# A change to a kernel

A Trainium2 kernel in raw Bass. Each change is traced through the code before it is run; then its result is given, and at the end why.

## The inputs

From the reference program:

~~~python
D_MODEL = 2048
BATCH = 1
SEQ = 256
DEPTH = 1
CHUNK = 64
Q_BLOCK = 128
N_MEM = 256
EPS = 1e-6
MLA_HEADS = 16
Q_LORA_RANK = 512
KV_LORA_RANK = 512
QK_NOPE_DIM = 128
QK_ROPE_DIM = 64
V_HEAD_DIM = 128
ROPE_BASE = 10000.0
MLA_WIDTH = MLA_HEADS * V_HEAD_DIM
MLSTM_HEADS = 8
MLSTM_QK_DIM = 128
MLSTM_V_DIM = 256
MLSTM_CONV = 4
MLSTM_QK_WIDTH = MLSTM_HEADS * MLSTM_QK_DIM
MLSTM_V_WIDTH = MLSTM_HEADS * MLSTM_V_DIM
CROSS_HEADS = 4
CROSS_HEAD_DIM = 128
CROSS_WIDTH = CROSS_HEADS * CROSS_HEAD_DIM
D_FF = 5632
FFN_CONV = 3
IN_SPLITS = (Q_LORA_RANK, KV_LORA_RANK, QK_ROPE_DIM,
             MLSTM_QK_WIDTH, MLSTM_QK_WIDTH, MLSTM_V_WIDTH, MLSTM_HEADS, MLSTM_HEADS, MLSTM_V_WIDTH,
             D_MODEL, D_MODEL)
IN_WIDTH = (Q_LORA_RANK + KV_LORA_RANK + QK_ROPE_DIM + 2 * MLSTM_QK_WIDTH + MLSTM_V_WIDTH
            + 2 * MLSTM_HEADS + MLSTM_V_WIDTH + 2 * D_MODEL)
kernel_name = "hybrid_mla_mlstm_gated_streaming_layer"
~~~

The reference program's inputs, by name, type and shape:

~~~text
x: float32 [1, 256, 2048]
mem: float32 [1, 256, 2048]
positions: int32 [1, 256]
g_mix: float32 [1, 2048]
w_in: float32 [1, 2048, 11344]
g_qa: float32 [1, 512]
w_qb: float32 [1, 512, 3072]
g_kva: float32 [1, 512]
w_kvb: float32 [1, 512, 4096]
g_qn_nope: float32 [1, 128]
g_qn_pe: float32 [1, 64]
g_kn_nope: float32 [1, 128]
g_kn_pe: float32 [1, 64]
conv_qk: float32 [1, 4, 2048]
b_if: float32 [1, 16]
g_hnorm: float32 [1, 8, 256]
p_a: float32 [1, 2048, 2048]
p_b: float32 [1, 2048, 2048]
w_out: float32 [1, 2048, 2048]
g_cross: float32 [1, 2048]
g_mem: float32 [1, 2048]
wq_c: float32 [1, 2048, 512]
wk_c: float32 [1, 2048, 512]
wv_c: float32 [1, 2048, 512]
g_cq: float32 [1, 128]
g_ck: float32 [1, 128]
wo_c: float32 [1, 512, 2048]
g_ffn: float32 [1, 2048]
w_up: float32 [1, 2048, 11264]
conv_ffn: float32 [1, 3, 11264]
b_conv_ffn: float32 [1, 11264]
w_down: float32 [1, 5632, 2048]
~~~

## The kernel

This version passes the check below. Parts that the changes do not touch are left out, as marked.

~~~python
import math
import numpy as np
from contextlib import ExitStack
import concourse.bass as bass
from concourse import mybir
F32 = mybir.dt.float32
F32R = mybir.dt.float32r
BF16 = mybir.dt.bfloat16
I32 = mybir.dt.int32
ALU = mybir.AluOpType
ACT = mybir.ActivationFunctionType
AX_X = mybir.AxisListType.X
P = 128
D = 2048
T = 256
TT = T // P
KC = D // P
HALF_ROOT = math.sqrt(0.5)
EPS = 1e-6
LORA = 512
LC = LORA // P
MLA_HEADS = 16
PAIRS = MLA_HEADS // 2
NOPE, ROPE = 128, 64
# ... lines 25 to 31 left out
FC = D_FF // P
CHUNK = 64
BLK = 512
NBLK = D // BLK
KPB = KC // 2
SLOTS = 4
N_NARROW = 2
G_QA = 0
G_NARROW = G_QA + KPB
G_KV = G_NARROW + N_NARROW
G_QK = G_KV + KPB
G_MLA = G_QK + KPB
MLA_PER = 2 + 2 + KPB
# ... lines 45 to 56 left out
DOWN_PER = 8
DOWN_ITER = FC * 2 // DOWN_PER
# ... lines 59 to 65 stand in the diff
    COLS[_name] = _at
    _at += _n
NCOLS = _at
class Pos:
    def __init__(self, base, j=0, per=0):
        self.base, self.j, self.per = base, j, per
    def n(self, c):
        return self.base + c if self.per == 0 else self.per * self.j + (self.base + c)
    def slot(self, c):
# ... lines 75 to 82 stand in the diff
            return ctx.enter_context(nc.sbuf_tensor(name, shape, dt))
        made = {}
        def sem(name):
            if name not in made:
                made[name] = ctx.enter_context(nc.semaphore(name))
            return made[name]
# ... lines 89 to 95 left out
            return res
        cols = sb("cols", [P, NCOLS])
# ... lines 98 to 104 stand in the diff
        a_tok = sb("a_tok", [P, TT, 8])
        e_tok = sb("e_tok", [P, TT, 8])
        w_raw = sb("w_raw", [P, SLOTS, 1024])
        w_hi = sb("w_hi", [P, SLOTS, 1024], F32R)
        w_lo = sb("w_lo", [P, SLOTS, 1024], F32R)
# ... lines 110 to 118 left out
        y_a, y_b, qa_t, kv_t, mem_t = rb["y_a"], rb["y_b"], rb["qa_t"], rb["kv_t"], rb["mem_t"]
        mem_tok, mem_n, ck, cv, cq, c_sq, c_p, c_pt, h_ff = (
            rb[n] for n in ("mem_tok", "mem_n", "ck", "cv", "cq", "c_sq", "c_p", "c_pt", "h_ff"))
        DV1 = ML_DV + 1
# ... lines 123 to 129 stand in the diff
             ("kpe", [P, 2, T], F32), ("ncm", [8, T], F32), ("cos_g", [P, TT, ROPE], F32),
             ("sin_g", [P, TT, ROPE], F32),
             ("gq", [P, 2, T], F32), ("gk", [P, 2, T], F32), ("gp", [P, T], F32),
             ("q_tok", [P, TT, 2, P], F32), ("k_tok", [P, TT, 2, P], F32),
             ("pe_n", [P, TT, 2, ROPE], F32), ("pe_tok", [P, TT, 2, ROPE], F32), ("pe_b", [P, TT, 2, ROPE], F32),
# ... lines 135 to 141 stand in the diff
             ("mg", [P, TT, BLK], F32)],
            [("x_pad", [P, 4096], F32), ("yc", [P, 4, 2, T], F32R), ("x_pad2", [P, 2048], F32),
             ("x_tok", [P, TT, D], F32), ("x_sq", [P, TT, BLK], F32)],
# ... lines 145 to 153 stand in the diff
                            "x_tok", "ua", "ub", "xa", "xb", "h_st", "r_diag", "r_bc"))
# ... lines 155 to 162 stand in the diff
            return a.rearrange("p t (h d) -> p t h d", h=2)
        ps = ctx.enter_context(nc.psum_tensor("ps", [P, 8, BLK], F32))
        GEMM, ATT = 0, 4
        STORES = [(half, t, n) for half in range(2) for t in range(TT) for n in range(2)]
        landed = [sem(f"landed{i}") for i in range(SLOTS)]
        hi_made, lo_made, w_used = sem("hi_made"), sem("lo_made"), sem("w_used")
        def col(name, i=0, rows=slice(0, P)):
            c = COLS[name] + i
            return cols[rows, c:c + 1]
# ... lines 172 to 180 left out
        def qk_bank(i):
            return GEMM + 2 * (i % 2)
# ... lines 183 to 202 stand in the diff
                sp.dma_start(w_raw[:, g % SLOTS, :], stream[g]).then_inc(landed[g % SLOTS], 16)
            for i, (half, t, n) in enumerate(STORES):
                c0 = (2 * half + n) * BLK
                sp.wait_ge(sem("out_made"), i + 1)
                sp.dma_start(out[t * P:(t + 1) * P, c0:c0 + BLK], x_tok[:, t, c0:c0 + BLK]
                             ).then_inc(sem("stored"), 16)
# ... lines 209 to 219 stand in the diff
            for t in range(TT):
                pool.dma_start(mem_tok[:, t, :], mem[t * P:(t + 1) * P, :]).then_inc(sem(f"mem_landed{t}"), 16)
            pool.wait_ge(sem("mg_lo"), 2 * NBLK)
            for t in range(TT):
# ... lines 224 to 233 stand in the diff
                        b_hi, b_lo = (w[:, s, k * BLK:(k + 1) * BLK] for w in (w_hi, w_lo))
                        o = ps[:, banks + t, :]
                        pe.matmul(o, a_hi, b_hi, start=(kc == 0), stop=False)
                        pe.matmul(o, a_hi, b_lo, start=False, stop=False)
                        mm = pe.matmul(o, a_lo, b_hi, start=False, stop=(kc == last_kc))
                mm.then_inc(w_used, 1)
# ... lines 240 to 275 left out
            def transposed_pair(n, src, i):
                if i >= 4:
                    pe.wait_ge(sem("norm_lo"), KC * n + 2 * (i - 3))
                for k in range(2):
                    for t in range(TT):
                        kc = 2 * i + k
                        mm = pe.transpose(ps[:, ATT + i % 4, k * T + t * P:k * T + (t + 1) * P],
                                          src[:, t, kc * P:(kc + 1) * P], ident)
                mm.then_inc(sem("norm_T"), 1)
            def normed(n):
# ... lines 286 to 310 stand in the diff
                for k in range(8):
# ... lines 312 to 317 stand in the diff
                    if i == 1 and b == 0:
                        pe.wait_ge(sem("lat_lo"), LC)
                    for k in range(2):
                        for t in range(TT):
                            kc = 2 * b + k
                            mm = pe.transpose(ps[:, ATT + 2 + b, k * T + t * P:k * T + (t + 1) * P],
                                              lat_tok[:, i, t, kc * P:(kc + 1) * P], ident)
# ... lines 325 to 330 stand in the diff
                    pe.wait_ge(sem("kpg_made"), 1)
                    pe.matmul(ps[0:ROPE, ATT + 1, T:2 * T], rot[0:ROPE, 0:ROPE], kpx[:, 1, :], start=True, stop=True,
                              skip_group_check=True).then_inc(sem("kp_rot"), 1)
                if c == 4:
                    latent_T(0)
            for c in range(KPB):
# ... lines 337 to 345 left out
                if c == 2:
                    pe.wait_ge(sem("rope_g"), 2)
                    for i in range(2):
                        for t in range(TT):
                            at = (2 * i + t) * ROPE
# ... lines 351 to 356 left out
            def mla_pass(pos, it, filler):
# ... lines 358 to 426 left out
                for h in range(2):
                    o = ps[:, A3, h * T:(h + 1) * T]
                    pe.matmul(o, v_pair[:, 0, h, :], prt[:, h, 0:T], start=(h == 0), stop=False,
                              skip_group_check=True)
# ... lines 431 to 438 left out
            def mlstm_pass(pos, j, bank):
# ... lines 440 to 442 left out
                for i in range(2):
                    q_all = qk[:, bass.ds(2 * j + i, 1), :]
                    q_late = qk[:, bass.ds(2 * j + i, 1), P:T]
                    pe.matmul(ps[:, ATT + i, 0:T], k_st[:, i, 0:P], q_all, start=True, stop=True,
                              skip_group_check=True)
                    mm = pe.matmul(ps[:, ATT + i, T:T + P], k_st[:, i, P:T], q_late, start=True, stop=True,
# ... lines 449 to 455 stand in the diff
                pe.wait_ge(sem("ml_p"), 2 * j + 2)
                for i in range(2):
                    v0, v1 = (v_aug[:, t, bass.ds(2 * j + i, 1), :] for t in range(TT))
# ... lines 459 to 541 left out
                pe.wait_ge(sem("norm_lo"), KC + max(KC - 4, 2 * (c + 1)))
# ... lines 543 to 606 left out
                        pe.wait_ge(sem("r_diag"), 2 * TT)
# ... lines 608 to 640 left out
        def _(act):
            def split(pos, c):
                if pos.per == 0 and pos.base + c + SLOTS >= G_END:
                    return
                s = pos.slot(c)
                act.wait_ge(landed[s], pos.landed(c + SLOTS))
                act.wait_ge(w_used, pos.n(c) + 1)
                act.activation(w_hi[:, s, :], w_raw[:, s, :], ACT.Copy).then_inc(hi_made, 1)
            def norm_begin(n, src, scratch, ready):
                for t in range(TT):
                    act.wait_ge(*ready[t])
                    act.activation(scratch[:, t, :], src[:, t, :], ACT.Square, accum_out=tiny[:, t:t + 1]
                                   ).then_inc(sem("norm_ss"), 1)
                norm_scale(n, src, scratch)
            def norm_scale(n, src, scratch):
# ... lines 656 to 666 stand in the diff
                                   scale=col(gain, kc)).then_inc(sem("norm_hi"), 1)
            def block_hi(pre, n, bank, gain):
                for b in range(2):
                    act.wait_ge(sem(pre + "_T"), 2 * n + b + 1)
                    for k in range(2):
                        kc = 4 * n + 2 * b + k
                        act.activation(u[:, kc, 0, :], ps[:, bank + b, k * T:(k + 1) * T], ACT.Copy,
                                       scale=col(gain, kc)).then_inc(sem(pre + "_hi"), 1)
            def block_squares(pre, n, at):
                cols_n = slice(n * BLK, (n + 1) * BLK)
                for t in range(TT):
# ... lines 678 to 682 left out
                    act.activation(x_sq[:, t, :], x_tok[:, t, cols_n], ACT.Square,
                                   accum_out=tiny[:, at + NBLK * t + n:at + NBLK * t + n + 1]
# ... lines 685 to 712 stand in the diff
                                   accum_out=tiny[:, 8 + 2 * i + t:9 + 2 * i + t]).then_inc(sem("lat_ss"), 1)
                act.wait_ge(sem("lat_mv"), i + 1)
                act.activation(tiny[:, 16 + 2 * i:18 + 2 * i], tiny[:, 12 + 2 * i:14 + 2 * i], ACT.Sqrt
# ... lines 716 to 718 left out
                for t in range(TT):
                    act.activation(lat_tok[:, i, t, :], ps[:, bank + t, :], ACT.Copy,
                                   scale=tiny[:, 20 + 2 * i + t:21 + 2 * i + t]).then_inc(sem("lat_n"), 1)
            def latent_hi(i, dst, gain):
                for b in range(2):
                    act.wait_ge(sem("lat_T"), 2 * i + b + 1)
                    for k in range(2):
                        kc = 2 * b + k
                        act.activation(dst[:, kc, 0, :], ps[:, ATT + 2 + b, k * T:(k + 1) * T], ACT.Copy,
                                       scale=col(gain, kc)).then_inc(sem("lat_hi"), 1)
# ... lines 729 to 737 stand in the diff
            act.activation(kpx[:, 2, :], gp[0:ROPE, :], ACT.Copy).then_inc(sem("kpx_made"), 1)
            act.activation(kpx[:, 0, :], gp[0:ROPE, :], ACT.Square).then_inc(sem("kpx_made"), 1)
            act.activation(zi8[:], gp[64:72, :], ACT.Copy).then_inc(sem("z8"), 1)
            act.activation(zf8[:], gp[96:104, :], ACT.Copy).then_inc(sem("z8"), 1)
            for c in range(KPB):
                split(pos, G_KV + c)
                if c == 0:
                    act.wait_ge(sem("f_made"), 1)
                    act.activation(g8a[:], zf8[:], ACT.Abs).then_inc(sem("ls_act"), 1)
                    act.wait_ge(sem("ls_act"), 1)
                    act.activation(g8b[:], g8a[:], ACT.Exp, scale=-1.0).then_inc(sem("ls_act"), 1)
# ... lines 749 to 761 left out
            for c in range(KPB):
# ... lines 763 to 767 left out
                if c == 3:
                    act.wait_ge(sem("rope_T"), 1)
                    for i, dst in enumerate((cos_g, sin_g)):
                        act.activation(dst[:], ps[:, ATT + 1, 2 * i * ROPE:2 * (i + 1) * ROPE].rearrange(
                            "p (t d) -> p t d", t=TT), ACT.Copy).then_inc(sem("tables"), 1)
                if c == 4:
                    latent_hi(1, kv_t, "g_kva")
            def conv_first(i):
                act.wait_ge(sem("z_made"), i + 1)
# ... lines 777 to 783 stand in the diff
                act.activation(prt[:], ps[:, ATT:ATT + 2, 0:384], ACT.Square).then_inc(sem("sqq_made"), 1)
                act.preload_act_table_set("natural_log_exp_and_others")
# ... lines 786 to 790 left out
                act.activation(y[:, :, 0:4], y[:, :, 0:4], ACT.Exp, scale=-0.5).then_inc(sem("rms_y"), 1)
                split(pos, 3)
                act.activation(pr[:, :, 0:T], ps[:, ATT + 2:ATT + 4, 0:T], ACT.Square).then_inc(sem("sqk_made"), 1)
                act.activation(v_pair[:], heads(ps[:, ATT + 2:ATT + 4, T:2 * T]), ACT.Copy).then_inc(sem("v_made"), 1)
# ... lines 795 to 797 left out
                act.activation(y[:, :, 4:6], y[:, :, 4:6], ACT.Exp, scale=-0.5).then_inc(sem("rms_y"), 1)
                split(pos, 4)
# ... lines 800 to 805 stand in the diff
                split(pos, 7)
                scores = (ATT + 3, ATT + 1)
                act.wait_ge(sem("neg_max"), it + 1)
                for h in range(2):
                    for t in range(TT):
                        n = 2 * h + t
                        act.activation(pr[:, h, t * P:t * P + (t + 1) * P],
                                       ps[:, scores[h], t * P:t * P + (t + 1) * P], ACT.Exp,
                                       bias=tiny[:, 28 + n:29 + n], scale=MLA_SCALE,
                                       accum_out=tiny[:, 32 + n:33 + n]).then_inc(sem("p_exp"), 1)
# ... lines 816 to 818 left out
                act.activation(prt[:, 1, :], ps[:, ATT + 2, 0:384], ACT.Copy).then_inc(sem("pt_1"), 1)
# ... lines 820 to 825 left out
                if filler == "v":
                    for t in range(TT):
                        act.activation(v_aug[:, t, bass.ds(2 * (it - 3), 2), 0:ML_DV],
                                       ps[:, GEMM + t, :].rearrange("p (h d) -> p h d", h=2), ACT.Copy,
                                       scale=r_x0[:, t:t + 1])
                act.wait_ge(sem("attended"), it + 1)
# ... lines 832 to 843 stand in the diff
                    act.activation(sig[:, t, :], ps[:, bank + t, :], ACT.Sigmoid, scale=r_x0[:, t:t + 1]).then_inc(sem("sig_made"), 1)
            act.wait_ge(sem("attended"), PAIRS)
# ... lines 846 to 852 left out
            def mlstm_pass(pos, j, bank):
# ... lines 854 to 877 left out
                for i in range(2):
                    act.wait_ge(sem("yb_T"), 2 * j + (i + 1))
                    for half in range(2):
                        n = 2 * i + half
                        act.activation(y_b[:, bass.ds(4 * j + n, 1), 0, :],
                                       ps[:, ATT + 2 + i, half * T:(half + 1) * T], ACT.Copy,
                                       scale=dcol("g_hnorm", 4 * j + n)).then_inc(sem("yb_hi"), 1)
# ... lines 885 to 1062 left out
        def _(dve):
            TTo, TS, STT = dve.tensor_tensor, dve.tensor_scalar, dve.scalar_tensor_tensor
            steps = 0
            def step(ins):
                nonlocal steps
                steps += 1
                ins.then_inc(sem("dve_step"), 1)
                dve.wait_ge(sem("dve_step"), steps)
            def split(pos, c):
                if pos.per == 0 and pos.base + c + SLOTS >= G_END:
                    return
                s = pos.slot(c)
# ... lines 1075 to 1081 stand in the diff
                dve.wait_ge(sem("norm_r"), n + 1)
                TS(scratch[:, 0, :], src[:, 0, :], tiny[:, 6:7], None, ALU.mult).then_inc(sem("norm_xn0"), 1)
            def norm_pair(n, dst, gain, i):
                dve.wait_ge(sem("norm_hi"), KC * n + 2 * i + 2)
                for k in range(2):
                    kc = 2 * i + k
                    STT(dst[:, kc, 1, :], ps[:, ATT + i % 4, k * T:(k + 1) * T], col(gain, kc),
                        dst[:, kc, 0, :].bitcast(F32), ALU.mult, ALU.subtract).then_inc(sem("norm_lo"), 1)
            def block_lo(pre, n, bank, gain):
                for b in range(2):
                    dve.wait_ge(sem(pre + "_hi"), 4 * n + 2 * b + 2)
                    for k in range(2):
                        kc = 4 * n + 2 * b + k
                        STT(u[:, kc, 1, :], ps[:, bank + b, k * T:(k + 1) * T], col(gain, kc),
# ... lines 1096 to 1147 stand in the diff
                    ).then_inc(sem("lat_mv"), 1)
                dve.wait_ge(sem("lat_rt"), i + 1)
                dve.reciprocal(tiny[:, 20 + 2 * i:22 + 2 * i], tiny[:, 16 + 2 * i:18 + 2 * i]
                               ).then_inc(sem("lat_r"), 1)
            def latent_lo(i, dst, gain):
                for b in range(2):
                    dve.wait_ge(sem("lat_hi"), 4 * i + 2 * b + 2)
                    for k in range(2):
# ... lines 1156 to 1166 stand in the diff
            dve.wait_ge(sem("kpx_made"), 2)
            TS(kpx[:, 1, :], kpx[:, 2, :], col("g_kn_pe", 0, slice(0, ROPE)), None, ALU.mult
               ).then_inc(sem("kpg_made"), 1)
            dve.wait_ge(sem("z8"), 2)
            TS(zf8[:], zf8[:], col("b_f", 0, slice(0, 8)), None, ALU.add).then_inc(sem("f_made"), 1)
            TS(zi8[:], zi8[:], col("b_i", 0, slice(0, 8)), None, ALU.add)
            for c in range(KPB):
                split(pos, G_KV + c)
                if c == 0:
                    dve.wait_ge(sem("ls_act"), 2)
                    TS(g8b[:], g8b[:], 1.0, None, ALU.add).then_inc(sem("e_plus"), 1)
# ... lines 1178 to 1229 left out
            def mla_pass(pos, it, taps=None):
# ... lines 1231 to 1292 left out
                for h in range(2):
                    for t in range(TT):
                        k = 2 * h + t
                        ins = TS(pr[:, h, t * P:t * P + (t + 1) * P], pr[:, h, t * P:t * P + (t + 1) * P],
# ... lines 1297 to 1314 left out
                TTo(y_a[:, pair_rows(it), 1, :], ps[:, ATT + 3, :].rearrange("p (h t) -> p h t", h=2),
                    y_a[:, pair_rows(it), 0, :].bitcast(F32), ALU.subtract).then_inc(sem("ya_lo"), 1)
# ... lines 1317 to 1324 left out
            dve.wait_ge(sem("attended"), PAIRS)
            def stage_m(j):
# ... lines 1327 to 1333 stand in the diff
                dve.wait_ge(sem("ml_scored"), j + 1)
                for i in range(2):
                    TS(w_ml[:, i, 0:T], ps[:, ATT + 2, i * T:(i + 1) * T],
                       a_tok[:, 0, bass.ds(2 * j + i, 1)], 0.0, ALU.add, ALU.min).then_inc(sem("ml_arg"), 1)
                    TS(w_ml[:, i, T:T + P], ps[:, ATT + 2, i * T + P:(i + 1) * T],
                       a_tok[:, 1, bass.ds(2 * j + i, 1)], 0.0, ALU.add, ALU.min).then_inc(sem("ml_arg"), 1)
                split(pos, 1)
                for i in range(2):
                    dve.wait_ge(sem("ml_w"), 2 * j + (i + 1))
                    for d in (0, T):
                        TTo(w_ml[:, i, d:d + P], w_ml[:, i, d:d + P], tri, ALU.mult).then_inc(sem("ml_tri"), 1)
# ... lines 1345 to 1368 left out
                for i in range(2):
                    for t in range(TT):
                        k = 2 * i + t
                        STT(hn[:, i, t, :], hn[:, i, t, :], tiny[:, 52 + k:53 + k],
                            sig[:, t, i * ML_DV:(i + 1) * ML_DV], ALU.mult, ALU.mult).then_inc(sem("yb_tok"), 1)
# ... lines 1374 to 1378 left out
                for i in range(2):
                    dve.wait_ge(sem("yb_hi"), 4 * j + 2 * (i + 1))
                    for half in range(2):
                        k = 2 * i + half
                        STT(y_b[:, bass.ds(4 * j + k, 1), 1, :].rearrange("p o t -> p (o t)"),
# ... lines 1384 to 1389 stand in the diff
            def merge_pass(pos, it, last):
                for c in range(KPB):
                    split(pos, c)
                dve.wait_ge(sem("sig_made"), TT * (NBLK + 1) + TT * it)
                for t in range(TT):
                    TTo(mg_a[:, t, :], ps[:, GEMM + t, :], sig[:, t, :], ALU.mult).then_inc(sem("mga"), 1)
# ... lines 1396 to 1398 left out
                for t in range(TT):
                    TTo(mg[:, t, :], ps[:, ATT + t, :], sgb[:, t, :], ALU.mult).then_inc(sem("mgb_read"), 1)
# ... lines 1401 to 1523 left out
                       ).then_inc(sem("r_diag"), 1)
# ... lines 1525 to 1608 left out
def lay_out(i):
    f = np.float32
    w_in = np.asarray(i["w_in"])[0]
    at = np.cumsum([0, 512, 512, 64, 1024, 1024, 2048, 8, 8, 2048, 2048, 2048])
# ... lines 1613 to 1661 left out
    stream = np.concatenate(chunks)
    assert stream.shape[0] == G_END
# ... lines 1664 to 1670 stand in the diff
        put(name, np.asarray(i[name])[0].reshape(LC, P).T, LC)
    for name in ("g_qn_nope", "g_kn_nope", "g_cq", "g_ck"):
# ... lines 1673 to 1678 left out
    put("inv_freq", np.tile(inv.astype(f), 4))
# ... lines 1680 to 1687 left out
    mats = np.zeros((P, 5 * P), f)
# ... lines 1689 to 1694 left out
    mats[:, 2 * P:3 * P] = 1.0 / P
    for h in range(2):
# ... lines 1697 to 1703 stand in the diff
    import concourse.bacc as bacc
    from concourse.bass_utils import run_bass_kernel_spmd
# ... lines 1706 to 1715 left out
~~~

## The check

Each version is built for the chip and then run in the instruction-level simulator with its race detector on. The run must end, and the outputs must be finite and agree with the reference within bounds. A version can fail by a data race, a semaphore race, a deadlock, NaN or inf, wrong values, a read of memory that it has not written, or a refusal by the build. The simulator fills memory that was never written with NaN and refuses most reads of bytes that still belong to an earlier tile.

## Change 1, to the kernel above

~~~diff
--- before.py
+++ after.py
@@ -59,7 +59,7 @@
 G_END = G_DOWN + FC * 2
 COLS = {}
 _at = 0
-for _name, _n in (("g_mix", KC), ("g_mem", KC), ("g_cross", KC), ("g_ffn", KC), ("g_qa", LC), ("g_kva", LC),
+for _name, _n in (("g_mem", KC), ("g_cross", KC), ("g_ffn", KC), ("g_qa", LC), ("g_kva", LC),
                   ("g_hnorm", KC), ("g_qn_nope", 1), ("g_kn_nope", 1), ("g_qn_pe", 1), ("g_kn_pe", 1),
                   ("g_qn_swap", 1), ("g_cq", 1), ("g_ck", 1), ("inv_freq", 1), ("b_i", 1), ("b_f", 1),
                   ("conv_qk", 64), ("conv_ffn", 2 * FC * 4), ("eps", 1)):
@@ -75,8 +75,9 @@
         return (self.base + c) % SLOTS
     def landed(self, c):
         uses = (self.base + c) // SLOTS + 1
-        return 16 * uses if self.per == 0 else (16 * self.per // SLOTS) * self.j + 16 * uses
-def build(nc, x, mem, positions, cols_d, mats_d, stream, out):
+        halves = 16 if (self.base + c) % SLOTS == 0 else 32
+        return 16 * uses + halves if self.per == 0 else (16 * self.per // SLOTS) * self.j + (16 * uses + halves)
+def build(nc, x, x_t, mem, positions, cols_d, mats_d, stream, out):
     ctx = ExitStack()
     with ctx:
         def sb(name, shape, dt=F32):
@@ -98,7 +99,7 @@
         mats = sb("mats", [P, 5 * P])
         ident, rot = mats[:, 0:P], mats[:, P:2 * P]
         mean_nope, mean_pe, tri = mats[:, 2 * P:3 * P], mats[:, 3 * P:4 * P], mats[:, 4 * P:5 * P]
-        ones8 = sb("ones8", [8, P])
+        ones = sb("ones", [P, P])
         q_early = sb("q_early", [P, P], BF16)
         k_late = sb("k_late", [P, P], BF16)
         tiny = sb("tiny", [P, 64])
@@ -123,7 +124,7 @@
         zv_b = TT * ML_HEADS * DV1 * 4
         zz = region(
             "zz", 16448 + 16384 + 24 * 1024,
-            [("x0_sq", [P, TT, D], F32), ("x0_pad", [P, 16], F32), ("x0_tok", [P, TT, D], F32)],
+            [("x0_t", [P, KC + KC * T], F32)],
             [("zv_pad", [P, zv_b // 4], F32), ("lat_tok", [P, 2, TT, LORA], F32), ("kpx", [ROPE, 3, T], F32),
              ("zi8", [8, T], F32), ("zf8", [8, T], F32), ("g8a", [8, T], F32), ("g8b", [8, T], F32)],
             [("v_aug", [P, TT, ML_HEADS, DV1], F32), ("qk", [P, 16, T], F32),
@@ -135,7 +136,7 @@
              ("v_pair", [P, TT, 2, P], F32), ("pr", [P, 2, 384], F32), ("prt", [P, 2, 384], F32),
              ("r0_bc", [P, 1, T], F32)],
             [("mpad", [P, zv_b // 4 + 16 * T + 5 * T], F32),
-             ("sig", [P, TT, BLK], F32), ("k_st", [P, 2, T], F32), ("m_st", [8, 2, T], F32),
+             ("sig", [P, TT, BLK], F32), ("k_st", [P, 2, T], F32), ("m_st", [P, 2, T], F32),
              ("w_ml", [P, 2, 384], F32), ("hn", [P, 2, TT, T], F32), ("junk", [P, T], F32)],
             [("mg_t", [P, KC, 2, T], F32R), ("mg_pad", [P, (zv_b + 16384 + 5120 - 32768) // 4], F32),
              ("mg_sig", [P, TT, BLK], F32), ("sgb", [P, TT, BLK], F32), ("mg_a", [P, TT, BLK], F32),
@@ -145,9 +146,9 @@
             [("ua", [P, 4, T], F32), ("ub", [P, 4, T], F32), ("xa", [P, 4, T], F32), ("xb", [P, 4, T], F32)],
             [("dpad", [P, 4096], F32), ("h_st", [P, 4, 2, T], F32R), ("r_diag", [P, TT, P], F32),
              ("r_bc", [P, 1, T], F32)])
-        (x0_sq, x0_tok, lat_tok, kpx, zi8, zf8, g8a, g8b, v_aug, qk, kpe, ncm, cos_g, sin_g, gq, gk, gp, q_tok,
+        (x0_t, lat_tok, kpx, zi8, zf8, g8a, g8b, v_aug, qk, kpe, ncm, cos_g, sin_g, gq, gk, gp, q_tok,
          k_tok, pe_n, pe_tok, pe_b, v_pair, pr, prt, r0_bc, sig, k_st, m_st, w_ml, hn, junk, mg_t, sgb, mg_a, mg, x_sq, yc, x_tok, ua, ub, xa, xb, h_st, r_diag, r_bc) = (
-            zz[n] for n in ("x0_sq", "x0_tok", "lat_tok", "kpx", "zi8", "zf8", "g8a", "g8b", "v_aug", "qk", "kpe",
+            zz[n] for n in ("x0_t", "lat_tok", "kpx", "zi8", "zf8", "g8a", "g8b", "v_aug", "qk", "kpe",
                             "ncm", "cos_g", "sin_g", "gq", "gk", "gp", "q_tok", "k_tok", "pe_n", "pe_tok", "pe_b",
                             "v_pair", "pr", "prt", "r0_bc",
                             "sig", "k_st", "m_st", "w_ml", "hn", "junk", "mg_t", "sgb", "mg_a", "mg", "x_sq", "yc",
@@ -155,8 +156,13 @@
         cos_t, sin_t = (q_tok[:, t, :, :].rearrange("p h d -> p (h d)") for t in range(TT))
         m_rms, y_rms, r_rms = tiny[:, 0:12], tiny[:, 12:24], tiny[:, 40:52]
         r0_diag = k_tok
+        x0_pairs = pr[:].rearrange("p h t -> p (h t)")
+        x0_pair, x0_sum = x0_pairs[:, 0:2 * T], x0_pairs[:, 2 * T:3 * T]
         z_qk = v_aug[:].rearrange("p t h d -> p (t h d)")[:, 12 * DV1:12 * DV1 + 4 * T].rearrange("p (m t) -> p m t", m=4)
         r_x0, eps_x0 = tiny[:, 62:64], tiny[:, 24:26]
+        XT_LANDED = [16, 32, 32, 32]
+        def x0_part(kc):
+            return x0_t[:, KC + kc * T:KC + (kc + 1) * T], x0_t[:, kc:kc + 1]
         def by_token(a):
             return a.rearrange("p (t g) -> p t g", t=TT)
         def heads(a):
@@ -183,20 +189,23 @@
         block = ctx.enter_context(nc.Block())
         @block.sync
         def _(sp):
-            sp.dma_start(ident, mats_d[:, 0:P]).then_inc(sem("ident_landed"), 16)
-            for half in range(2):
-                for t in range(TT):
-                    cs = slice(half * D // 2, (half + 1) * D // 2)
-                    sp.dma_start(x0_tok[:, t, cs], x[t * P:(t + 1) * P, cs]).then_inc(sem(f"x_landed{half}"), 16)
-                for g in (2 * half, 2 * half + 1):
-                    sp.dma_start(w_raw[:, g, :], stream[g]).then_inc(landed[g], 16)
-            turns = G_END // SLOTS - 1
+            def x_piece(i):
+                cs = slice(KC + 2 * i * T if i else 0, KC + 2 * (i + 1) * T)
+                return sp.dma_start(x0_t[:, cs], x_t[:, cs])
+            for g in range(SLOTS):
+                x_piece(g).then_inc(landed[g] if g else sem("xt_landed"), 16)
+                sp.dma_start(w_raw[:, g, :], stream[g]).then_inc(landed[g], 16)
+            for g in range(SLOTS):
+                x_piece(SLOTS + g).then_inc(landed[g], 16)
+                sp.wait_ge(lo_made, g + 1)
+                sp.dma_start(w_raw[:, g, :], stream[SLOTS + g]).then_inc(landed[g], 16)
+            turns = G_END // SLOTS - 2
             with sp.Fori(0, turns) as j:
                 for g in range(SLOTS):
-                    sp.wait_ge(lo_made, SLOTS * j + (g + 1))
+                    sp.wait_ge(lo_made, SLOTS * j + (SLOTS + g + 1))
                     sp.wait_ge(landed[g], 16)
                     sp.dma_start(w_raw[:, g, :],
-                                 stream[bass.ds(SLOTS * j + (SLOTS + g), 1)].rearrange("o p n -> p (o n)")
+                                 stream[bass.ds(SLOTS * j + (2 * SLOTS + g), 1)].rearrange("o p n -> p (o n)")
                                  ).then_inc(landed[g], 16)
             for g in range(G_END - G_END % SLOTS, G_END):
                 sp.wait_ge(lo_made, g - SLOTS + 1)
@@ -209,11 +218,39 @@
             sp.wait_ge(sem("stored"), 16 * NBLK * TT)
         @block.gpsimd
         def _(pool):
-            pool.dma_start(cols[:, 0:KC], cols_d[:, 0:KC]).then_inc(sem("g_mix_landed"), 16)
-            pool.wait_ge(sem("x_landed0"), 32)
-            pool.dma_start(cols[:, KC:], cols_d[:, KC:]).then_inc(sem("cols_landed"), 16)
-            pool.dma_start(mats[:, P:], mats_d[:, P:]).then_inc(sem("mats_landed"), 16)
-            pool.dma_start(gq[:, 0, :].bitcast(I32), positions.partition_broadcast(P)).then_inc(sem("pos_landed"), 16)
+            pool.wait_ge(landed[3], 32)
+            pool.dma_start(mats[:], mats_d).then_inc(sem("consts_landed"), 16)
+            pool.dma_start(cols[:], cols_d).then_inc(sem("consts_landed"), 16)
+            pool.dma_start(gq[:, 0, :].bitcast(I32), positions.partition_broadcast(P)).then_inc(sem("consts_landed"), 16)
+            angle, term = prt[:, 0, 0:T], prt[:, 1, 0:T]
+            done = 0
+            def ang(ins):
+                nonlocal done
+                done += 1
+                ins.then_inc(sem("angles"), 1)
+                pool.wait_ge(sem("angles"), done)
+            pool.wait_ge(sem("consts_landed"), 48)
+            TWO_PI = 2 * np.pi
+            c1 = 6.28125
+            c2 = float(np.floor((TWO_PI - c1) * 2 ** 20) / 2 ** 20)
+            c3 = float(TWO_PI - c1 - c2)
+            BIG = 1.5 * 2.0 ** 23
+            PI_IN = 3.1415925
+            ang(pool.tensor_copy(gq[:, 1, :], gq[:, 0, :].bitcast(I32)))
+            ang(pool.tensor_scalar(gq[:, 1, :], gq[:, 1, :], col("inv_freq"), None, ALU.mult))
+            ang(pool.tensor_scalar(angle, gq[:, 1, :], float(1.0 / TWO_PI), BIG, ALU.mult, ALU.add))
+            ang(pool.tensor_scalar(angle, angle, BIG, None, ALU.subtract))
+            ang(pool.tensor_scalar(term, angle, -c1, None, ALU.mult))
+            ang(pool.tensor_tensor(gk[:, 0, :], term, gq[:, 1, :], ALU.add))
+            ang(pool.tensor_scalar(term, angle, -c2, None, ALU.mult))
+            ang(pool.tensor_tensor(gk[:, 0, :], term, gk[:, 0, :], ALU.add))
+            ang(pool.tensor_scalar(term, angle, -c3, None, ALU.mult))
+            ang(pool.tensor_tensor(gk[:, 0, :], term, gk[:, 0, :], ALU.add))
+            ang(pool.tensor_scalar(angle, gk[:, 0, :], float(np.pi / 2), -TWO_PI, ALU.is_gt, ALU.mult))
+            ang(pool.tensor_scalar(term, gk[:, 0, :], float(np.pi / 2), None, ALU.add))
+            ang(pool.tensor_tensor(gk[:, 1, :], term, angle, ALU.add))
+            ang(pool.tensor_scalar(gk[:, 1, :], gk[:, 1, :], -PI_IN, PI_IN, ALU.max, ALU.min))
+            pool.tensor_scalar(gk[:, 0, :], gk[:, 0, :], -PI_IN, PI_IN, ALU.max, ALU.min).then_inc(sem("angles"), 1)
             pool.wait_ge(sem("kpe_made"), 3)
             pool.dma_start(kpe[ROPE:2 * ROPE, 1, :], kpe[0:ROPE, 0, :]).then_inc(sem("kpe_copied"), 16)
             pool.wait_ge(w_used, G_WOUT)
@@ -224,10 +261,11 @@
                 pool.dma_start(x_tok[:, t, :], x[t * P:(t + 1) * P, :]).then_inc(sem(f"x_again{t}"), 16)
         @block.tensor
         def _(pe):
-            def by_tokens(pos, c, act, kc0, last_kc, banks):
+            def by_tokens(pos, c, act, kc0, last_kc, banks, half_ready=False):
                 s = pos.slot(c)
-                pe.wait_ge(lo_made, pos.n(c) + 1)
                 for k in range(2):
+                    if k or not half_ready:
+                        pe.wait_ge(lo_made, pos.n(c) + 1)
                     kc = kc0 + k
                     for t in range(TT):
                         a_hi, a_lo = (act[:, kc, half, t * P:(t + 1) * P] for half in (0, 1))
@@ -286,25 +324,20 @@
                 pe.wait_ge(sem("norm_xn0"), n)
                 pe.wait_ge(sem("norm_xn1"), n)
             pos = Pos(0)
-            pe.wait_ge(sem("ident_landed"), 16)
-            pe.wait_ge(sem("x_landed0"), 32)
-            for i in range(4):
-                transposed_pair(0, x0_tok, i)
+            pe.wait_ge(sem("x0_steps"), 1)
+            for i in range(16):
+                zero = y_a[:, 0, :, :].rearrange("p h t -> p (h t)")
+                pe.matmul(ps[:, ATT + 3, :], zero[:, 0:P], zero, start=True, stop=True)
             for c in range(KPB):
                 pe.wait_ge(sem("norm_lo"), 2 * (c + 1))
-                by_tokens(pos, G_QA + c, u, 2 * c, KC - 1, GEMM)
                 if c == 0:
-                    pe.wait_ge(sem("x_landed1"), 32)
-                if c < 4:
-                    transposed_pair(0, x0_tok, 4 + c)
+                    pe.wait_ge(sem("x0_steps"), 2)
+                by_tokens(pos, G_QA + c, u, 2 * c, KC - 1, GEMM, half_ready=(c == 0))
             def spread(diag, bank):
                 for t in range(TT):
                     mm = pe.matmul(ps[:, bank, t * P:(t + 1) * P], mean_nope, diag[:, t, :], start=True, stop=True,
                                    skip_group_check=True)
                 mm.then_inc(sem("r_spread"), 1)
-            pe.wait_ge(sem("mats_landed"), 16)
-            pe.wait_ge(sem("r_diag"), TT)
-            spread(r0_diag[:, :, 0, :], ATT + 1)
             for c in range(N_NARROW):
                 sl = pos.slot(G_NARROW + c)
                 pe.wait_ge(lo_made, G_NARROW + c + 1)
@@ -312,6 +345,11 @@
                     kc = 8 * c + k
                     mm = feature_tile(ps[:, ATT, 0:T], sl, k * P, (k + 1) * P, u, kc, kc == 0, kc == KC - 1)
                 mm.then_inc(w_used, 1)
+            pe.wait_ge(sem("x0_steps"), 3)
+            for t in range(TT):
+                mm = pe.matmul(ps[:, ATT + 1, t:t + 1], x0_sum[:, t * P:(t + 1) * P], ones[:, 0:1], start=True,
+                               stop=True, skip_group_check=True)
+            mm.then_inc(sem("norm_ms"), 1)
             def latent_T(i):
                 pe.wait_ge(sem("lat_n"), TT * (i + 1))
                 for b in range(2):
@@ -325,6 +363,10 @@
                     mm.then_inc(sem("lat_T"), 1)
             for c in range(KPB):
                 by_tokens(pos, G_KV + c, u, 2 * c, KC - 1, GEMM + 2)
+                if c == 0:
+                    pe.wait_ge(sem("consts_landed"), 48)
+                    pe.wait_ge(sem("r_diag"), TT)
+                    spread(r0_diag[:, :, 0, :], ATT + 1)
                 if c == 2:
                     pe.wait_ge(sem("kpx_made"), 2)
                     pe.matmul(ps[0:ROPE, ATT + 1, 0:T], mean_pe[0:ROPE, 0:ROPE], kpx[:, 0, :], start=True, stop=True)
@@ -449,7 +491,7 @@
                                    skip_group_check=True)
                 if j:
                     pe.wait_ge(sem("yb_lo"), 4 * j - 2)
-                mm = pe.matmul(ps[:, ATT + 2, :], ones8[:], m_st[:].rearrange("p h t -> p (h t)"), start=True,
+                mm = pe.matmul(ps[:, ATT + 2, :], ones[:], m_st[:].rearrange("p h t -> p (h t)"), start=True,
                                stop=True).then_inc(sem("ml_scored"), 1)
                 for c in (1, 2, 3):
                     by_tokens(pos, c, u, 2 * c, KC - 1, bank)
@@ -656,11 +698,11 @@
                 act.wait_ge(sem("norm_mv"), n + 1)
                 act.activation(tiny[:, 4:6], tiny[:, 2:4], ACT.Sqrt).then_inc(sem("norm_rt"), 1)
                 act.wait_ge(sem("norm_r"), n + 1)
-                act.wait_ge(sem("norm_ss"), TT * min(n + 1, 3))
+                act.wait_ge(sem("norm_ss"), 4 + TT)
                 act.activation(scratch[:, 1, :], src[:, 1, :], ACT.Copy, scale=tiny[:, 7:8]
                                ).then_inc(sem("norm_xn1"), 1)
             def norm_pair(n, dst, gain, i):
-                act.wait_ge(sem("norm_T"), KC // 2 * n + i + 1)
+                act.wait_ge(sem("norm_T"), i + 1)
                 for k in range(2):
                     kc = 2 * i + k
                     act.activation(dst[:, kc, 0, :], ps[:, ATT + i % 4, k * T:(k + 1) * T], ACT.Copy,
@@ -685,28 +727,38 @@
                                    ).then_inc(sem(pre + "_ss"), 1)
             def wout_bank(n):
                 return GEMM + 2 * (1 - n % 2)
-            def first_split(g):
-                act.wait_ge(landed[g], 16)
-                act.activation(w_hi[:, g, :], w_raw[:, g, :], ACT.Copy).then_inc(hi_made, 1)
-            def x0_squares(t):
-                act.wait_ge(sem("x_landed0"), 32)
-                act.wait_ge(sem("x_landed1"), 32)
-                act.activation(x0_sq[:, t, :], x0_tok[:, t, :], ACT.Square, accum_out=tiny[:, t:t + 1]
-                               ).then_inc(sem("norm_ss"), 1)
+            def x0_high(i):
+                for k in range(2):
+                    kc = 2 * i + k
+                    a, g = x0_part(kc)
+                    act.activation(u[:, kc, 0, :], a, ACT.Copy, scale=g).then_inc(sem("norm_hi"), 1)
             pos = Pos(0)
-            act.wait_ge(sem("g_mix_landed"), 16)
+            act.preload_act_table_set("natural_log_exp_and_others")
             for g in range(SLOTS):
-                norm_pair(0, u, "g_mix", g)
-                first_split(g)
+                if g == 0:
+                    act.wait_ge(sem("xt_landed"), 16)
+                else:
+                    act.wait_ge(landed[g], 32)
+                x0_high(g)
+                if g == 0:
+                    act.wait_ge(landed[0], 16)
+                    act.activation(w_hi[:, 0, 0:BLK], w_raw[:, 0, 0:BLK], ACT.Copy).then_inc(sem("half_hi"), 1)
+                    act.activation(w_hi[:, 0, BLK:], w_raw[:, 0, BLK:], ACT.Copy).then_inc(hi_made, 1)
+                else:
+                    act.activation(w_hi[:, g, :], w_raw[:, g, :], ACT.Copy).then_inc(hi_made, 1)
             for c in range(KPB):
                 if c < 4:
-                    norm_pair(0, u, "g_mix", 4 + c)
+                    act.wait_ge(landed[c], 48 if c == 0 else 64)
+                    x0_high(4 + c)
                 split(pos, G_QA + c)
-                if c in (1, 2):
-                    x0_squares(c - 1)
-                if c == 4:
-                    act.wait_ge(sem("norm_mv"), 1)
-                    act.activation(tiny[:, 4:6], tiny[:, 2:4], ACT.Sqrt).then_inc(sem("norm_rt"), 1)
+                if 2 <= c < 6:
+                    act.wait_ge(sem("norm_lo"), 4 * (c - 1))
+                    part = x0_t[:, KC + 4 * (c - 2) * T:KC + 4 * (c - 1) * T]
+                    act.activation(part, part, ACT.Square).then_inc(sem("norm_ss"), 1)
+            for c in range(N_NARROW):
+                split(pos, G_NARROW + c)
+            act.wait_ge(sem("norm_mv"), 1)
+            act.activation(tiny[:, 4:6], tiny[:, 2:4], ACT.Sqrt).then_inc(sem("norm_rt"), 1)
             def latent(i, bank):
                 for t in range(TT):
                     act.activation(lat_tok[:, i, t, :], ps[:, bank + t, :], ACT.Square,
@@ -729,9 +781,7 @@
             latent(0, GEMM)
             act.wait_ge(sem("r_spread"), 1)
             act.activation(r0_bc[:, 0, :], ps[:, ATT + 1, 0:T], ACT.Copy).then_inc(sem("r_bc"), 1)
-            for c in range(N_NARROW):
-                split(pos, G_NARROW + c)
-            act.wait_ge(sem("angles"), 1)
+            act.wait_ge(sem("angles"), 15)
             act.activation(sin_t, gk[:, 0, :], ACT.Sin).then_inc(sem("tables"), 1)
             act.activation(cos_t, gk[:, 1, :], ACT.Sin).then_inc(sem("tables"), 1)
             act.wait_ge(sem("narrow"), 1)
@@ -777,7 +827,6 @@
                 for m in range(4):
                     act.activation(qk[:, 4 * i + m, :], z_qk[:, m, :], ACT.Copy,
                                    scale=col("conv_qk", 16 * i + (4 * m + 3))).then_inc(sem("cv_first"), 1)
-            conv_first(0)
             def mla_pass(pos, it, filler):
                 split(pos, 0)
                 split(pos, 1)
@@ -800,6 +849,8 @@
                 act.wait_ge(sem("mla_T"), 3 * it + 1)
                 act.activation(gq[:].rearrange("p h t -> p (h t)"), ps[:, ATT, :], ACT.Copy).then_inc(sem("gq_made"), 1)
                 split(pos, 5)
+                if isinstance(it, int) and it < 4:
+                    conv_first(it)
                 split(pos, 6)
                 act.wait_ge(sem("mla_T"), 3 * it + 2)
                 act.activation(gp[:], ps[:, ATT + 1, 0:T], ACT.Copy).then_inc(sem("gq_made"), 1)
@@ -832,12 +883,10 @@
                 act.activation(y_a[:, pair_rows(it), 0, :],
                                ps[:, ATT + 3, :].rearrange("p (h t) -> p h t", h=2), ACT.Copy
                                ).then_inc(sem("ya_hi"), 1)
-                if filler == "qk":
-                    conv_first(it + 1)
-            for j in range(3):
-                mla_pass(Pos(G_MLA + j * MLA_PER), j, "qk")
-            with act.Fori(0, 4) as j:
-                mla_pass(Pos(G_MLA + 3 * MLA_PER, j, MLA_PER), j + 3, "v")
+            for j in range(4):
+                mla_pass(Pos(G_MLA + j * MLA_PER), j, "qk" if j < 3 else "v")
+            with act.Fori(0, 3) as j:
+                mla_pass(Pos(G_MLA + 4 * MLA_PER, j, MLA_PER), j + 4, "v")
             mla_pass(Pos(G_MLA + 7 * MLA_PER), 7, "zo")
             def sigmoid_block(bank):
                 for t in range(TT):
@@ -1075,7 +1124,7 @@
                 dve.wait_ge(hi_made, pos.n(c) + SLOTS + 1)
                 TTo(w_lo[:, s, :], w_raw[:, s, :], w_hi[:, s, :].bitcast(F32), ALU.subtract).then_inc(lo_made, 1)
             def norm_begin(n, src, scratch):
-                dve.wait_ge(sem("norm_ss"), TT * (n + 1))
+                dve.wait_ge(sem("norm_ss"), 4 + TT)
                 TS(tiny[:, 2:4], tiny[:, 0:2], 1.0 / D, EPS, ALU.mult, ALU.add).then_inc(sem("norm_mv"), 1)
                 dve.wait_ge(sem("norm_rt"), n + 1)
                 dve.reciprocal(tiny[:, 6:8], tiny[:, 4:6]).then_inc(sem("norm_r"), 1)
@@ -1096,52 +1145,64 @@
                             u[:, kc, 0, :].bitcast(F32), ALU.mult, ALU.subtract).then_inc(sem(pre + "_lo"), 1)
             def wout_bank(n):
                 return GEMM + 2 * (1 - n % 2)
-            dve.memset(ones8[:], 1.0)
+            dve.memset(y_a[:, 0, :, :].bitcast(F32), 0.0).then_inc(sem("x0_steps"), 1)
+            dve.memset(ones[:], 1.0)
             step(dve.memset(q_early[:], 0.0))
             step(dve.memset(k_late[:], 0.0))
             dve.memset(q_early[0:1, 0:CHUNK], 1.0)
             dve.memset(k_late[0:1, CHUNK:2 * CHUNK], -1e30)
             pos = Pos(0)
+            def x0_low(i):
+                dve.wait_ge(sem("norm_hi"), 2 * i + 2)
+                for k in range(2):
+                    kc = 2 * i + k
+                    a, g = x0_part(kc)
+                    STT(u[:, kc, 1, :], a, g, u[:, kc, 0, :].bitcast(F32), ALU.mult, ALU.subtract
+                        ).then_inc(sem("norm_lo"), 1)
             for g in range(SLOTS):
-                norm_pair(0, u, "g_mix", g)
+                x0_low(g)
+                if g == 0:
+                    dve.wait_ge(sem("half_hi"), 1)
+                    TTo(w_lo[:, 0, 0:BLK], w_raw[:, 0, 0:BLK], w_hi[:, 0, 0:BLK].bitcast(F32), ALU.subtract
+                        ).then_inc(sem("x0_steps"), 1)
+                    dve.wait_ge(hi_made, 1)
+                    TTo(w_lo[:, 0, BLK:], w_raw[:, 0, BLK:], w_hi[:, 0, BLK:].bitcast(F32), ALU.subtract
+                        ).then_inc(lo_made, 1)
+                    continue
                 dve.wait_ge(hi_made, g + 1)
                 TTo(w_lo[:, g, :], w_raw[:, g, :], w_hi[:, g, :].bitcast(F32), ALU.subtract).then_inc(lo_made, 1)
-            for c in range(6):
+            for c in range(KPB):
                 if c < 4:
-                    norm_pair(0, u, "g_mix", 4 + c)
+                    x0_low(4 + c)
                 split(pos, G_QA + c)
-                if c == 3:
-                    dve.wait_ge(sem("norm_ss"), TT)
-                    TS(tiny[:, 2:4], tiny[:, 0:2], 1.0 / D, EPS, ALU.mult, ALU.add).then_inc(sem("norm_mv"), 1)
-                    dve.wait_ge(sem("norm_mv"), 1)
-                    step(TS(eps_x0, tiny[:, 2:4], EPS, None, ALU.mult))
-                if c == 4:
-                    dve.wait_ge(sem("norm_rt"), 1)
-                    dve.reciprocal(r_x0, tiny[:, 4:6]).then_inc(sem("norm_r"), 1)
-                    dve.wait_ge(sem("norm_r"), 1)
-                    for t in range(TT):
-                        dve.wait_ge(sem("ident_landed"), 16)
-                        TS(r0_diag[:, t, 0, :], ident, r_x0[:, t:t + 1], float(P), ALU.mult, ALU.mult
-                           ).then_inc(sem("r_diag"), 1)
-            TWO_PI = 2 * np.pi
-            c1 = 6.28125
-            c2 = float(np.floor((TWO_PI - c1) * 2 ** 20) / 2 ** 20)
-            c3 = float(TWO_PI - c1 - c2)
-            BIG = 1.5 * 2.0 ** 23
-            PI_IN = 3.1415925
-            dve.wait_ge(sem("pos_landed"), 16)
-            dve.wait_ge(sem("cols_landed"), 16)
-            step(dve.tensor_copy(gq[:, 1, :], gq[:, 0, :].bitcast(I32)))
-            step(TS(gq[:, 1, :], gq[:, 1, :], col("inv_freq"), None, ALU.mult))
-            step(TS(gp[:], gq[:, 1, :], float(1.0 / TWO_PI), BIG, ALU.mult, ALU.add))
-            step(TS(gp[:], gp[:], BIG, None, ALU.subtract))
-            step(STT(gk[:, 0, :], gp[:], -c1, gq[:, 1, :], ALU.mult, ALU.add))
-            step(STT(gk[:, 0, :], gp[:], -c2, gk[:, 0, :], ALU.mult, ALU.add))
-            step(STT(gk[:, 0, :], gp[:], -c3, gk[:, 0, :], ALU.mult, ALU.add))
-            step(TS(gp[:], gk[:, 0, :], float(np.pi / 2), -TWO_PI, ALU.is_gt, ALU.mult))
-            step(STT(gk[:, 1, :], gk[:, 0, :], float(np.pi / 2), gp[:], ALU.add, ALU.add))
-            step(TS(gk[:, 1, :], gk[:, 1, :], -PI_IN, PI_IN, ALU.max, ALU.min))
-            TS(gk[:, 0, :], gk[:, 0, :], -PI_IN, PI_IN, ALU.max, ALU.min).then_inc(sem("angles"), 1)
+                if 3 <= c < 7:
+                    g = c - 3
+                    dve.wait_ge(sem("norm_ss"), g + 1)
+                    at = KC + 4 * g * T
+                    two = x0_t[:, at:at + 2 * T], x0_t[:, at + 2 * T:at + 4 * T]
+                    if g == 0:
+                        step(TTo(x0_pair, two[0], two[1], ALU.add))
+                    else:
+                        for part in two:
+                            step(TTo(x0_pair, x0_pair, part, ALU.add))
+            TTo(x0_sum, x0_pair[:, 0:T], x0_pair[:, T:2 * T], ALU.add).then_inc(sem("x0_steps"), 1)
+            def x0_stats():
+                dve.wait_ge(sem("norm_ms"), 1)
+                TS(tiny[:, 2:4], ps[:, ATT + 1, 0:TT], 1.0 / D, EPS, ALU.mult, ALU.add).then_inc(sem("norm_mv"), 1)
+                dve.wait_ge(sem("norm_mv"), 1)
+                step(TS(eps_x0, tiny[:, 2:4], EPS, None, ALU.mult))
+            def x0_root():
+                dve.wait_ge(sem("norm_rt"), 1)
+                dve.reciprocal(r_x0, tiny[:, 4:6]).then_inc(sem("norm_r"), 1)
+                dve.wait_ge(sem("norm_r"), 1)
+                dve.wait_ge(sem("consts_landed"), 48)
+                for t in range(TT):
+                    TS(r0_diag[:, t, 0, :], ident, r_x0[:, t:t + 1], float(P), ALU.mult, ALU.mult
+                       ).then_inc(sem("r_diag"), 1)
+            split(pos, G_NARROW)
+            x0_stats()
+            x0_root()
+            split(pos, G_NARROW + 1)
             def latent(i):
                 dve.wait_ge(sem("lat_ss"), TT * (i + 1))
                 STT(tiny[:, 12 + 2 * i:14 + 2 * i], tiny[:, 8 + 2 * i:10 + 2 * i], 1.0 / LORA, eps_x0, ALU.mult, ALU.add
@@ -1156,11 +1217,7 @@
                         kc = 2 * b + k
                         STT(dst[:, kc, 1, :], ps[:, ATT + 2 + b, k * T:(k + 1) * T], col(gain, kc),
                             dst[:, kc, 0, :].bitcast(F32), ALU.mult, ALU.subtract).then_inc(sem("lat_lo"), 1)
-            for c in (6, 7):
-                split(pos, G_QA + c)
             latent(0)
-            for c in range(N_NARROW):
-                split(pos, G_NARROW + c)
             dve.wait_ge(w_used, G_NARROW + N_NARROW)
             dve.wait_ge(sem("r_bc"), 1)
             TTo(gp[:], ps[:, ATT, 0:T], r0_bc[:, 0, :], ALU.mult).then_inc(sem("narrow"), 1)
@@ -1327,7 +1384,7 @@
                 if j:
                     dve.wait_ge(sem("ml_scored"), j)
                 for i in range(2):
-                    TS(m_st[:, i, :], ncm[:], mats[0:8, 2 * j + i:2 * j + i + 1], None, ALU.mult
+                    TS(m_st[0:8, i, :], ncm[:], mats[0:8, 2 * j + i:2 * j + i + 1], None, ALU.mult
                        ).then_inc(sem("m_staged"), 1)
             def mlstm_pass(pos, j):
                 split(pos, 0)
@@ -1384,6 +1441,7 @@
                             ps[:, ATT + 2 + i, half * T:(half + 1) * T], dcol("g_hnorm", 4 * j + k),
                             y_b[:, bass.ds(4 * j + k, 1), 0, :].bitcast(F32).rearrange("p o t -> p (o t)"),
                             ALU.mult, ALU.subtract).then_inc(sem("yb_lo"), 1)
+            step(dve.memset(m_st[:], 0.0))
             stage_m(0)
             for j in range(NBLK):
                 mlstm_pass(Pos(G_ML + j * KPB), j)
@@ -1664,7 +1722,9 @@
     cols = np.zeros((P, NCOLS), f)
     def put(name, v, n=1):
         cols[:v.shape[0], COLS[name]:COLS[name] + n] = v.reshape(v.shape[0], n)
-    for name in ("g_mix", "g_mem", "g_cross", "g_ffn"):
+    g_mix = np.asarray(i["g_mix"])[0].reshape(KC, P).T
+    x_t = np.concatenate([g_mix, np.asarray(i["x"])[0].reshape(T, KC, P).transpose(2, 1, 0).reshape(P, KC * T)], 1)
+    for name in ("g_mem", "g_cross", "g_ffn"):
         put(name, np.asarray(i[name])[0].reshape(KC, P).T, KC)
     put("g_hnorm", np.asarray(i["g_hnorm"])[0].reshape(KC, P).T, KC)
     for name in ("g_qa", "g_kva"):
@@ -1697,7 +1757,7 @@
         mats[h * ROPE:(h + 1) * ROPE, 3 * P + h * ROPE:3 * P + (h + 1) * ROPE] = 1.0 / ROPE
     mats[:, 4 * P:5 * P] = np.triu(np.ones((P, P), f))
     return {
-        "x": np.asarray(i["x"])[0], "mem": np.asarray(i["mem"])[0], "positions": np.asarray(i["positions"])[0],
+        "x": np.asarray(i["x"])[0], "x_t": x_t, "mem": np.asarray(i["mem"])[0], "positions": np.asarray(i["positions"])[0],
         "cols": cols, "mats": mats, "stream": stream,
     }
 def kernel(**inputs):
~~~

### Trace

1. Hunks in order.
   - `COLS` loses `g_mix`.
   - `landed()` adds 16 (slot 0) or 32 (other slots).
   - `ones8` becomes `ones` [P,P].
   - `x0_t` [P, 16+4096] replaces `x0_tok`/`x0_sq`, and `m_st` grows to 128 rows.
   - `x0_pair`/`x0_sum` alias `pr`.
   - SP sends eight x pieces on `xt_landed` and `landed[0..3]`, and the loop shifts by one turn.
   - Pool loads constants on `consts_landed` and computes angles in `gq`, `gk`, `prt`.
   - PE drops the x transposes, adds 16 warm matmuls into bank ATT+3, `half_ready`, and a mean in ATT+1 (`norm_ms`).
   - `norm_ss`/`norm_T` waits are renumbered.
   - ACT gains `x0_high`, in-place squares and a moved `conv_first`.
   - DVE gains `x0_low`, sums, stats and a memset of `m_st`.
   - The host builds `x_t`.

2. Host layout. `reshape(T, KC, P).transpose(2, 1, 0)` gives [p, kc, t], with 16 gain columns in front. Piece 0 covers columns 0 to 16+512. Piece 7 covers 16+3584 to 16+4096. Every byte of `x0_t` is written, and `x0_part(kc)` indexes it correctly.

3. Region. `x0_t` is 4112*4 = 16448 bytes, the same as `zv_pad`, and `lat_tok` starts after it. `gq`, `gk`, `pr`, `prt` lie above the third layout's offset 32832. The second layout ends at 16448+8192+3072+4096 = 31808. The early Pool writes into `gq`, `gk`, `prt` and the sums in `pr` therefore overlap neither `x0_t` nor `lat_tok`.

4. Final counts on `landed`. Slot 0 gets chunk 0 (16), x piece 4 (32), chunk 4 (48), chunk 8 (64). `Pos.landed(4)` = 32+16 = 48 and `landed(8)` = 48+16 = 64. Slot 1 gets x piece 1 and chunk 1 (32), piece 5 (48), chunk 5 (64), and `landed(5)` = 32+32 = 64. The totals agree. The last loop trip loads chunk 4*(turns-1)+11 = 4*(G_END//4)-1, and the tail loop follows it. No chunk is skipped.

5. Does each total identify the DMA that is needed? SP's first loop ends with chunk 3. The second loop begins `x_piece(SLOTS + g).then_inc(landed[g], 16)`, and only afterwards comes `sp.wait_ge(lo_made, g + 1)`. At g=0 nothing stands between issuing chunk 0 on `landed[0]` and issuing piece 4 on `landed[0]` except the issue of other DMAs. Both can be in flight, and ACT's wait is `act.wait_ge(landed[0], 16)` before it reads `w_raw[:, 0, 0:BLK]`.

6. The Trainium skill's DMA page says each of up to 16 engines posts its own +1, that completion is not FIFO per issuing engine, and that two in-flight DMAs sharing a semaphore let a wait pass before the first has landed. Here engine 0 may have posted for chunk 0 and piece 4 while engine 15 has posted neither. Then 16 is reached with part of `w_raw` slot 0 missing. The wait of 16 can be met by different increments.

7. Is this closed by something else on ACT? ACT first waits `xt_landed` 16 and runs `x0_high(0)`; `xt_landed` covers piece 0 only. Nothing there proves chunk 0. SP has no wait on ACT or DVE before piece 4. The suspicion stands.

8. Slots 1 to 3. ACT waits `landed[g]` 32 for piece g plus chunk g. Piece 5 on `landed[1]` follows `lo_made` 1, which shows only that chunk 0 was split; ACT may not yet have passed its `landed[1]` wait. Three DMAs, 48 increments, can then serve a wait for 32. `lo_made` 2 covers slot 1, but SP waits for it only after piece 5 is issued. Slots 2 and 3 repeat the pattern, and Pool's `landed[3]` 32 faces piece 7 likewise. In the earlier code no second DMA on `landed[g]` was issued before `lo_made` g+1.

9. Second-round waits. `landed[0]` 48 and `landed[c]` 64 are full totals at that time. Chunk 8 waits `lo_made` 5, which follows ACT's split of chunk 4 and hence the 48 wait. These close.

10. `half_ready`. PE at c=0, k=0 waits `x0_steps` 2, raised after `half_hi` and the low half; it reads columns 0 to 511 only. k=1 waits `lo_made` 1. `x0_steps` is raised by DVE alone, in order 1, 2, 3, so each value names one instruction.

11. Warm matmuls read `y_a`, zeroed before `x0_steps` 1, and write ATT+3, which the printed lines read only after PE restarts it. Whether the builder accepts a bitcast memset as a producer for that operand the Trainium skill does not say; nothing printed refuses it.

12. In-place squares. At c=2 ACT waits `norm_lo` 4, so kc 0 to 3 have been read by DVE; at c=5 it waits 16. Piece i=7 gets its high part at c=3, before the last square. DVE sums group 0 at c=3 after `norm_ss` 1, and group 3 at c=6 after 4. No cycle arises: DVE has run `x0_low(7)` at c=3 before needing `norm_ss` 4.

13. Mean. PE waits `x0_steps` 3 after both narrow chunks. These need `lo_made` 10, from DVE's `split(5)`, before the DVE sum. `norm_ms` then frees `x0_stats`, ACT's square root frees `x0_root`, and `r_diag` frees `spread` after the first KV chunk (`lo_made` 11, DVE `split(6)`). DVE's read of ATT+1 precedes `r_diag`, so the spread does not collide with it.

14. Pool angles. Every step but the last waits on its own count; ACT waits for 15, and 14 `ang` calls plus one make 15. Operands are all SBUF. `inv_freq` follows `consts_landed` 48, a full total.

15. `m_st` rows 8 to 127 are zeroed by a stepped memset after `attended`, then rows 0 to 7 are staged. `ones` is written early on DVE, before its later signals. The 128-row product therefore reads written bytes.

16. `conv_first(it)` now waits `z_made` it+1 between splits 5 and 6. The DVE lines consuming `cv_first` are left out, so a cycle there cannot be judged. The `norm_ss` wait 4+TT equals four squares plus two from one later norm; other callers are left out.

17. Ranking. The shared `landed[g]` is met first, on `landed[0]` at ACT's first weight split, and the missing ordering is independent of data. The layout, counts, banks and new sums close. The forecast is a semaphore race, provided the detector treats DMAs from one queue as unordered in completion, as the Trainium skill does.

Verdict before the run: it fails with a semaphore race (chance of passing: 24 in 100).

### Result

The version failed with a semaphore race.

~~~text
SemaphoreRace: Activation (I-5560) waits for semaphore $100 landed0 >= 16, which can be met by SP (I-53) (incremented it to 16) and also by SP (I-60) (incremented it to 32): on hardware the wait may pass after either.
~~~

## Trying a fix

Steps 5 and 8 found it: I-5560 is ACT's 16 wait on `landed0`, I-53 chunk 0 (to 16), I-60 piece 4 (to 32). Each second piece must follow `lo_made` g+1; SP's loop wait of 16, also splitting piece g from chunk g, needs the full 48 or 64.

~~~diff
--- before.py
+++ after.py
@@ -197,6 +197,6 @@
                 sp.dma_start(w_raw[:, g, :], stream[g]).then_inc(landed[g], 16)
             for g in range(SLOTS):
+                sp.wait_ge(lo_made, g + 1)
                 x_piece(SLOTS + g).then_inc(landed[g], 16)
-                sp.wait_ge(lo_made, g + 1)
                 sp.dma_start(w_raw[:, g, :], stream[SLOTS + g]).then_inc(landed[g], 16)
             turns = G_END // SLOTS - 2
@@ -204,5 +204,5 @@
                 for g in range(SLOTS):
                     sp.wait_ge(lo_made, SLOTS * j + (SLOTS + g + 1))
-                    sp.wait_ge(landed[g], 16)
+                    sp.wait_ge(landed[g], 48 if g == 0 else 64)
                     sp.dma_start(w_raw[:, g, :],
                                  stream[bass.ds(SLOTS * j + (2 * SLOTS + g), 1)].rearrange("o p n -> p (o n)")
~~~

`lo_made` g+1 comes after ACT's wait on `landed[g]`, so piece 4+g can no longer feed it; Pool's wait for 32 on `landed[3]` is covered too. First-round splits need none of pieces 4 to 7, so no cycle arises. The loop waits equal the full totals already reached by the loop's first trip. No semaphore or space is added. The main risk is a second fault, such as the moved `conv_first` with its left-out DVE consumer. Chance of passing: 77 in 100.

The patched version passed the check.

The run confirms the moved wait together with the new loop wait; the patched version was not run on a chip. Moving `lo_made` g+1 cures the fault and gives up issuing pieces 4 to 7 before it. "SP's loop wait of 16 [...] needs the full 48 or 64" overstates: `lo_made` 5+g, waited for just before, follows ACT's wait for that total, so a chip needs no higher count there. Nor must each second piece follow `lo_made` g+1: a semaphore of its own, with ACT's waits changed to match, would also part it from chunk g.

## Why change 1 failed

The Trainium skill's DMA page gives the rule: with two DMAs in flight on one semaphore, early engine completions of the second can fill the first's count. ACT could then copy `w_raw` slot 0 before chunk 0 has fully landed, so a chip could be harmed (not run). Before the change the x loads had semaphores of their own, and chunk 4 waited for `lo_made` 1.

The trace in hindsight. The verdict before the run was right. Steps 5 to 7 decided it: no wait between the two DMAs on `landed[0]`, and a wait of 16 on ACT.

Step 3's offset 32832 is the sum of `v_aug` (16448) and `qk` (16384), which stand before `kpe` in the printed third layout; only the body of `region` and the definitions of `ML_HEADS` and `ML_DV` are not printed.

The other slots' races (step 8) are not named by the message; the patched version has none of them, since the wait now precedes pieces 5 to 7. DMAs in flight together still share a semaphore (piece g with chunk g on slots 1 to 3, and on every slot piece 4+g with chunk 4+g), but ACT waits for their full totals: 32, then 48 on slot 0 and 64 on the others. The passing run leaves the checker no objection to the warm matmuls of step 11 or the moved `conv_first` of step 16.

To carry over. When a change adds a DMA to a semaphore that already counts another, check, for every wait with a lower count that the waiter does not already know to be met, that the new DMA is issued only after proof that the wait was passed or that the DMAs which the wait counts have landed. The proof must come before that DMA, not merely before the DMA after it.
